# A change to a kernel

A Trainium2 kernel in Tile. Each change is traced through the code before it is run; then its result is given, and at the end why.

## The inputs

From the reference program:

~~~python
D_MODEL = 1024
BATCH = 1
SEQ = 256
DEPTH = 2
GRID_W = 64
CTX_LEN = 256
D_FF = 2816
N_SUB = 3
N_MOD = 3 * N_SUB
FFN_HALF = 0.5
NORM_EPS = 1e-6
ROPE_THETA = 10000.0
DEEP_ALPHA = (2 * DEPTH) ** 0.25
DEEP_BETA = (8 * DEPTH) ** -0.25
A_HEADS = 8
A_KV = 2
A_HD = 64
WINDOW = 128
BLOCK = 128
B_HEADS = 4
B_DK = 128
B_DV = 128
CONV_K = 5
CHUNK = 64
C_HEADS = 8
C_KV = 2
C_HD = 128
Q_BLOCK = 128
N_EVEN = (DEPTH + 1) // 2
N_ODD = DEPTH // 2
A_Q = A_HEADS * A_HD
A_KVW = A_KV * A_HD
B_QK = B_HEADS * B_DK
B_VW = B_HEADS * B_DV
B_QKV = 2 * B_QK + B_VW
AB_SIZES = (A_Q, A_KVW, A_KVW, B_QKV, B_VW, B_HEADS, B_HEADS, B_HEADS, B_HEADS)
AB_IN = A_Q + 2 * A_KVW + B_QKV + B_VW + 4 * B_HEADS
AB_OUT = A_Q + B_VW
C_IN = C_HEADS * C_HD + 2 * C_KV * C_HD
C_OUT = C_HEADS * C_HD
kernel_name = 'hybrid_dit_window_delta_axial_gqa'
_drawn_inputs = setup_inputs
def setup_inputs(seed: int = 0) -> dict:
    key = jax.random.key(seed)
    ks = jax.random.split(key, 24)
    f32 = jnp.float32
    nrm = lambda k, shape, sc: jax.random.normal(k, shape, f32) * sc
    dt = jnp.exp(jax.random.uniform(ks[13], (N_EVEN, 2, B_HEADS), f32, np.log(1e-3), np.log(1e-1)))
    return {
        'x': nrm(ks[0], (BATCH, SEQ, D_MODEL), 1.0),
        'c': nrm(ks[1], (BATCH, D_MODEL), 1.0),
        'ctx': nrm(ks[2], (BATCH, CTX_LEN, D_MODEL), 1.0),
        'c_ctx': nrm(ks[3], (D_MODEL,), 1.0),
        'ada_w': nrm(ks[4], (DEPTH, D_MODEL, N_MOD * D_MODEL), 0.5 * D_MODEL ** -0.5),
        'ada_b': nrm(ks[5], (DEPTH, N_MOD * D_MODEL), 0.02),
        'ln_g': 1.0 + nrm(ks[6], (DEPTH, N_SUB, D_MODEL), 0.02),
        'ln_b': nrm(ks[7], (DEPTH, N_SUB, D_MODEL), 0.02),
        'ffn_w_gu': nrm(ks[8], (DEPTH, 2, D_MODEL, 2 * D_FF), D_MODEL ** -0.5),
        'ffn_w_down': nrm(ks[9], (DEPTH, 2, D_FF, D_MODEL), DEEP_BETA * D_FF ** -0.5),
        'ab_w_in': nrm(ks[10], (N_EVEN, D_MODEL, AB_IN), D_MODEL ** -0.5),
        'ab_conv_w': nrm(ks[11], (N_EVEN, CONV_K, B_QKV), CONV_K ** -0.5),
        'ab_a_log': jnp.log(jax.random.uniform(ks[12], (N_EVEN, 2, B_HEADS), f32, 1.0, 16.0)),
        'ab_dt_bias': dt + jnp.log(-jnp.expm1(-dt)),
        'ab_gnorm': 1.0 + nrm(ks[14], (N_EVEN, B_DV), 0.02),
        'ab_sink': nrm(ks[15], (N_EVEN, A_HEADS), 0.5),
        'ab_w_out': nrm(ks[16], (N_EVEN, AB_OUT, D_MODEL), DEEP_BETA * AB_OUT ** -0.5),
        'c_w_in': nrm(ks[17], (N_ODD, D_MODEL, C_IN), D_MODEL ** -0.5),
        'c_q_norm': 1.0 + nrm(ks[18], (N_ODD, C_HD), 0.02),
        'c_k_norm': 1.0 + nrm(ks[19], (N_ODD, C_HD), 0.02),
        'c_w_out': nrm(ks[20], (N_ODD, C_OUT, D_MODEL), DEEP_BETA * C_OUT ** -0.5),
    }
def setup_inputs(seed=0):
    import zlib
    import numpy as np
    out = dict(_drawn_inputs(seed))
    spreads = {}
    factors = {'ctx': 5.439,
     'c_ctx': 2.86,
     'ada_b': 7.157,
     'ab_a_log': 7.827,
     'ab_dt_bias': 4.274,
     'ab_gnorm': 29.69,
     'ab_sink': 64.0,
     'c_q_norm': 25.892,
     'c_k_norm': 24.262}
    for name, (base, spread) in spreads.items():
        noise = np.random.default_rng([zlib.crc32(name.encode()), seed]).standard_normal(out[name].shape)
        drawn = base * np.exp(spread * noise) if base else spread * noise
        out[name] = __import__('jax').numpy.asarray(drawn.astype(out[name].dtype))
    for name, factor in factors.items():
        out[name] = (out[name] * factor).astype(out[name].dtype)
    return out
~~~

## The kernel

This version passes the check below. Parts that the changes do not touch are left out, as marked.

~~~python
from contextlib import ExitStack, contextmanager
import numpy as np
import concourse.bass as bass
import concourse.tile as tile
from concourse import mybir
from concourse._compat import with_exitstack
from concourse.masks import make_identity
F32 = mybir.dt.float32
F32R = mybir.dt.float32r
AF = mybir.ActivationFunctionType
ALU = mybir.AluOpType
AX = mybir.AxisListType
PSUM = bass.MemoryType.PSUM
DRAM = bass.MemoryType.DRAM
D = 1024
KD = 8
TOK = 512
LAT = 256
DFF = 2816
NFF = 22
# ... lines 21 to 28 stand in the diff
    def __init__(self, ctx, tc, io):
        self.ctx, self.tc, self.nc, self.io = ctx, tc, tc.nc, io
        pool = lambda name, bufs=1, **kw: ctx.enter_context(tc.tile_pool(name=name, bufs=bufs, **kw))
        self.pool = pool
        self.const = pool("const")
        self.res = pool("res")
        self.dram = pool("dram", space=DRAM)
        self.wr_bufs, self.ws_bufs = WR_BUFS, WS_BUFS
        self.dbg = None
# ... lines 38 to 46 stand in the diff
        return self.ps.tile([128, 512], F32, tag=tag, name=name or tag, bufs=self.ps_bufs[tag])
    def setup(self):
        nc, c, io = self.nc, self.const, self.io
        self.ident = c.tile([128, 128], F32, name="ident")
        make_identity(nc, self.ident)
        self.mhalf = c.tile([128, 16], F32, name="mhalf")
        nc.gpsimd.memset(self.mhalf, -0.5)
        self.phalf = c.tile([128, 16], F32, name="phalf")
        nc.gpsimd.memset(self.phalf, 0.5)
        self.st = c.tile([128, KD, 32], F32, name="st")
        nc.gpsimd.memset(self.st, 0.0)
        self.cols = c.tile([128, 18, KD, 2], F32, name="cols")
        self.lncol = c.tile([128, 2, 6, KD], F32, name="lncol")
        self.r = self.res.tile([128, 4, D], F32, tag="r", name="r")
        self.new_ht()
        self.gsc = self.dram.tile([6, 2, D], F32, name="gsc")
        cc = c.tile([16, 128], F32, name="cc")
        nc.sync.dma_start(out=cc[0:8], in_=io["c"].rearrange("a (k p) -> (a k) p", p=128))
        nc.sync.dma_start(out=cc[8:16], in_=io["c_ctx"].rearrange("(k p) -> k p", p=128))
        nc.scalar.activation(out=cc, in_=cc, func=AF.Silu)
        pt = self.bank("x")
        nc.tensor.transpose(out=pt[:, 0:16], in_=cc, identity=self.ident[:16, :16])
        nc.vector.tensor_copy(
            out=self.st[:, :, 0:2], in_=pt[:, 0:16].rearrange("p (j k) -> p k j", j=2)
        )
        lg = c.tile([96, 128], F32, name="lg")
        nc.scalar.dma_start(out=lg[0:48], in_=io["ln_g"].rearrange("a b (k p) -> (a b k) p", p=128))
        nc.scalar.dma_start(out=lg[48:96], in_=io["ln_b"].rearrange("a b (k p) -> (a b k) p", p=128))
        pt = self.bank("x")
        nc.tensor.transpose(out=pt[:, 0:96], in_=lg, identity=self.ident[:96, :96])
        nc.vector.tensor_copy(out=self.lncol.rearrange("p a b k -> p (a b k)"), in_=pt[:, 0:96])
    def ada_steps(self, u, startup=False):
        nc, io = self.nc, self.io
# ... lines 80 to 82 left out
        def begin():
            br = self.adp.tile([128, 512], F32, tag="br", name="br", bufs=1)
            nc.gpsimd.memset(br, 0.0)
            for g in range(4):
                l, s = ls[g // 2]
                o = s * D + (g % 2) * 512
                nc.gpsimd.dma_start(
                    out=br[32 * g:32 * g + 2, :], in_=io["ada_b"][l, o:o + 512].partition_broadcast(2)
                )
            state["br"] = br
            state["pt"] = self.bank("x", "pada")
        def step(k):
            if k == 0:
                begin()
            if startup and k >= 2 and k < 6:
                wa = self.wts.tile([128, 2048], F32, tag="wr", name="wa", bufs=self.wr_bufs)
            else:
                wa = self.adp.tile([128, 2048], F32, tag="wa", name="wa", bufs=2)
            aw = io["ada_w"]
            if ls[0][0] == ls[1][0]:
                l, s = ls[0]
                nc.sync.dma_start(out=wa, in_=aw[l, k * 128:(k + 1) * 128, s * D:s * D + 2048])
            else:
                for h, (l, s) in enumerate(ls):
                    nc.sync.dma_start(
                        out=wa[:, h * D:(h + 1) * D], in_=aw[l, k * 128:(k + 1) * 128, s * D:(s + 1) * D]
                    )
            for g in range(4):
                nc.tensor.matmul(
                    out=state["pt"][32 * g:32 * g + 32, :],
                    lhsT=self.st[:, k, :],
# ... lines 114 to 118 left out
        def end():
            rows = self.adp.tile([128, 512], F32, tag="rows", name="rows", bufs=1)
            nc.vector.tensor_tensor(out=rows, in0=state["pt"], in1=state["br"], op=ALU.add)
            if any(m % 3 != 2 for m in mats):
                pt2 = self.bank("x", "padat")
# ... lines 124 to 133 left out
            for mi, m in enumerate(mats):
# ... lines 135 to 141 left out
    def load_gate(self, sub, lat_only=False):
        nc = self.nc
        self.gate = self.row.tile([128, 2, D], F32, tag="gate", name="gate", bufs=1)
        for j in range(1 if lat_only else 2):
            nc.gpsimd.dma_start(
                out=self.gate[:, j, :], in_=self.gsc[sub, j, :].partition_broadcast(128)
            )
# ... lines 149 to 157 stand in the diff
        shift, scale = self.cols[:, m], self.cols[:, m + 1]
        A = self.const.tile([128, KD, 2], F32, tag="mA", name="mA", bufs=2)
        B = self.const.tile([128, KD, 2], F32, tag="mB", name="mB", bufs=2)
        nc.vector.tensor_scalar(out=A, in0=scale, scalar1=1.0, scalar2=None, op0=ALU.add)
        if sub == 0:
            nc.vector.tensor_copy(out=B, in_=shift)
        else:
            g = self.lncol[:, 0, sub - 1].unsqueeze(2).to_broadcast([128, KD, 2])
            b = self.lncol[:, 1, sub - 1].unsqueeze(2).to_broadcast([128, KD, 2])
            nc.vector.tensor_tensor(out=B, in0=A, in1=b, op=ALU.mult)
            nc.vector.tensor_tensor(out=B, in0=B, in1=shift, op=ALU.add)
            nc.vector.tensor_tensor(out=A, in0=A, in1=g, op=ALU.mult)
        self.mA, self.mB = A, B
    def transpose_tb(self, j):
        nc = self.nc
        t0 = j * LAT
        for k2 in range(KD // 2):
            pt = self.bank("dn", "ptr")
            for kk in range(2):
                k = 2 * k2 + kk
                for tb in range(2):
                    nc.tensor.transpose(
                        out=pt[:, kk * 256 + tb * 128:kk * 256 + tb * 128 + 128],
                        in_=self.r[:, 2 * j + tb, k * 128:(k + 1) * 128],
                        identity=self.ident,
                    )
            for kk in range(2):
                k = 2 * k2 + kk
                src = pt[:, kk * 256:(kk + 1) * 256]
                a, b = self.mA[:, k, j:j + 1], self.mB[:, k, j:j + 1]
                hi, lo = self.hi[:, k, t0:t0 + LAT], self.lo[:, k, t0:t0 + LAT]
                h32 = self.row.tile([128, LAT], F32, tag="h32", name="h32", bufs=3)
                if kk == 0:
                    nc.scalar.activation(out=hi, in_=src, func=AF.Identity, scale=a, bias=b)
                    nc.vector.tensor_scalar(out=h32, in0=src, scalar1=a, scalar2=b, op0=ALU.mult, op1=ALU.add)
                    eng = nc.gpsimd
                else:
# ... lines 195 to 201 stand in the diff
        st = self.const.tile([128, 2, 6], F32, tag="bns", name="bns", bufs=4)
        for h in range(2):
            nc.vector.bn_stats(out=st[:, h, :], in_=x[:, h * 512:(h + 1) * 512])
        mv = self.const.tile([128, 4], F32, tag="mv", name="mv", bufs=4)
        nc.vector.bn_aggr(out=mv[:, 0:2], in_=st)
        nc.vector.tensor_scalar(out=mv[:, 2:3], in0=mv[:, 1:2], scalar1=EPS, scalar2=None, op0=ALU.add)
        nc.gpsimd.tensor_tensor(out=mv[:, 3:4], in0=mv[:, 2:3], in1=self.mhalf[:, 0:1], op=ALU.pow)
# ... lines 209 to 218 stand in the diff
        t = self.wts.tile([128, 2048], F32, tag="wr", name="wr", bufs=self.wr_bufs)
        v = t[:, 0:a * b].rearrange("p (a b) -> p a b", a=a)
        (eng or self.nc.sync).dma_start(out=v, in_=src)
        return v
    def split_w(self, raw):
        a, b = raw.shape[1], raw.shape[2]
        nc = self.nc
        hi = self.wts.tile([128, 1024], F32R, tag="wh", name="wh", bufs=self.ws_bufs)
        lo = self.wts.tile([128, 1024], F32R, tag="wl", name="wl", bufs=self.ws_bufs)
        hv = hi[:, 0:a * b].rearrange("p (a b) -> p a b", a=a)
        lv = lo[:, 0:a * b].rearrange("p (a b) -> p a b", a=a)
        nc.scalar.activation(out=hv, in_=raw, func=AF.Copy)
        nc.vector.tensor_tensor(out=lv, in0=raw, in1=hv.bitcast(F32), op=ALU.subtract)
        return hv, lv
# ... lines 233 to 237 left out
    def proj(self, pt, hv, lv, rg, m=128):
        t0, t1 = rg
        for k in range(KD):
            self.mm3(
                pt[0:m, t0:t1], (hv[:, k, 0:m], lv[:, k, 0:m]),
                (self.hi[:, k, t0:t1], self.lo[:, k, t0:t1]), k == 0, k == KD - 1,
            )
    def ffn(self, sub, lat_only=False, fill=()):
        nc, io, tc = self.nc, self.io, self.tc
        l, i = sub // 3, (sub % 3) // 2
        wgu = io["ffn_w_gu"][l, i].rearrange("(k p) f -> p k f", p=128)
        wdn = io["ffn_w_down"][l, i].rearrange("(k p) f -> p k f", p=128)
        NT = LAT if lat_only else TOK
# ... lines 251 to 288 stand in the diff
            for k0 in range(0, nk, 4):
                n = min(4, nk - k0)
                raw = self.load_w(w[:, k0:k0 + n, dh * 512:(dh + 1) * 512])
                for a in range(0, n, 2):
                    b = min(a + 2, n)
# ... lines 294 to 309 stand in the diff
        rv = self.r[:, t, ds]
        tm = self.row.tile([128, 512], F32, tag="tm", name="tm", bufs=2)
        nc.vector.scalar_tensor_tensor(
# ... lines 313 to 355 stand in the diff
        nc.vector.tensor_copy(out=self.identR, in_=self.ident)
        self.maskR = c.tile([P, 2, P], F32R, name="maskR")
        self.tri = c.tile([P, 2, P], F32, name="tri")
        tmp = self.tmp("m")[:, 0:P]
        for d in range(2):
            sg = 1 if d == 0 else -1
            nc.gpsimd.memset(tmp, 0.0)
            nc.gpsimd.affine_select(
                out=tmp, in_=tmp, pattern=[[sg, P]], compare_op=ALU.is_ge, fill=-1e30, base=0, channel_multiplier=-sg,
            )
            nc.vector.tensor_copy(out=self.maskR[:, d], in_=tmp)
            nc.gpsimd.memset(self.tri[:, d], 1.0)
            nc.gpsimd.affine_select(
                out=self.tri[:, d], in_=self.tri[:, d],
                pattern=[[sg, P]], compare_op=ALU.is_ge, fill=0.0, base=0, channel_multiplier=-sg,
# ... lines 371 to 374 left out
        V = nc.vector
# ... lines 376 to 378 left out
        cw = self.tmp("m")[0:60, 0:P]
        nc.scalar.dma_start(out=cw, in_=io["ab_conv_w"][0].rearrange("j (k p) -> (j k) p", p=P))
        pt = self.bank("x", "pcw")
        nc.tensor.transpose(out=pt[:, 0:60], in_=cw, identity=self.ident[:60, :60])
        self.cw = c.tile([P, 5, 12], F32, name="cwc")
        nc.vector.tensor_copy(out=self.cw.rearrange("p j k -> p (j k)"), in_=pt[:, 0:60])
        self.hd = c.tile([P, 2, 8], F32, name="hd")
        nc.gpsimd.dma_start(out=self.hd[:, 0], in_=io["ab_a_log"][0].rearrange("d h -> (d h)").partition_broadcast(P))
        nc.gpsimd.dma_start(out=self.hd[:, 1], in_=io["ab_dt_bias"][0].rearrange("d h -> (d h)").partition_broadcast(P))
        self.gn = c.tile([P, 1], F32, name="gn")
        nc.gpsimd.dma_start(out=self.gn, in_=io["ab_gnorm"][0].rearrange("(p o) -> p o", o=1))
        self.sink = c.tile([P, 8], F32, name="sink")
# ... lines 391 to 397 stand in the diff
        return self.tp.tile([128, 512], F32, tag=tag, name=tag, bufs=self.tp_bufs[tag])
    def sm(self, shape, name):
        return self.abc.tile(shape, F32, name=name)
    def ab_gates(self, w):
        nc, P = self.nc, 128
        sm = self.sm
        raw = self.load_w(w[:, :, 2816:2832])
        hv, lv = self.split_w(raw)
        pt = self.bank("x", "pg")
        self.proj(pt, hv, lv, (0, TOK), m=16)
        gf = self.tmp("m")[0:16, :]
        nc.vector.tensor_copy(out=gf, in_=pt[0:16, :])
        pt = self.bank("x", "pgt")
        for tb in range(4):
# ... lines 412 to 416 left out
        V = nc.vector
        sh = [P, 4, 8]
        y, u, s, q, beta, g = (sm(sh, n) for n in ("gy", "gu", "gs", "gq", "beta", "gg"))
        bc = lambda v: v.unsqueeze(1).to_broadcast(sh)
        nc.scalar.activation(out=beta, in_=gt[:, :, 0:8], func=AF.Exp, scale=-1.0)
        V.tensor_tensor(out=y, in0=gt[:, :, 8:16], in1=bc(self.hd[:, 1]), op=ALU.add)
        V.scalar_tensor_tensor(out=u, in0=y, scalar=-1.0, in1=y, op0=ALU.mult, op1=ALU.min)
# ... lines 424 to 426 left out
        V.tensor_scalar(out=beta, in0=beta, scalar1=1.0, scalar2=None, op0=ALU.add)
        V.reciprocal(out=beta, in_=beta)
        V.tensor_scalar(out=s, in0=u, scalar1=2.0, scalar2=None, op0=ALU.add)
        V.reciprocal(out=s, in_=s)
        V.tensor_tensor(out=s, in0=s, in1=u, op=ALU.mult)
        V.tensor_tensor(out=u, in0=s, in1=s, op=ALU.mult)
        V.tensor_scalar(out=q, in0=u, scalar1=1.0 / 19, scalar2=None, op0=ALU.mult)
        for n in (17, 15, 13, 11, 9, 7, 5, 3):
            V.scalar_tensor_tensor(out=q, in0=q, scalar=1.0 / n, in1=u, op0=ALU.add, op1=ALU.mult)
        V.scalar_tensor_tensor(out=q, in0=q, scalar=1.0, in1=s, op0=ALU.add, op1=ALU.mult)
        V.tensor_scalar(out=y, in0=y, scalar1=0.0, scalar2=None, op0=ALU.max)
        V.scalar_tensor_tensor(out=y, in0=q, scalar=2.0, in1=y, op0=ALU.mult, op1=ALU.add)
        V.scalar_tensor_tensor(out=g, in0=y, scalar=-1.0, in1=bc(ea), op0=ALU.mult, op1=ALU.mult)
        self.beta = beta
        pt = self.bank("x", "pgc")
# ... lines 442 to 455 left out
        V.tensor_tensor(out=self.ekt, in0=gl, in1=gc, op=ALU.subtract)
# ... lines 457 to 459 left out
        V.tensor_scalar(out=self.negegc, in0=self.negegc, scalar1=-1.0, scalar2=None, op0=ALU.mult)
        self.gc = gc
        pt = self.bank("x", "pgr")
        for tb in range(4):
            nc.tensor.transpose(out=pt[0:8, tb * P:(tb + 1) * P], in_=gc[:, tb, :], identity=self.ident)
        self.gr = self.abc.tile([64, 512], F32R, name="gr")
        nc.gpsimd.memset(self.gr.bitcast(F32), 0.0)
        V.tensor_copy(out=self.gr[0:8, :], in_=pt[0:8, :])
        V.tensor_tensor(
            out=self.gr[32:40, :], in0=pt[0:8, :], in1=self.gr[0:8, :].bitcast(F32), op=ALU.subtract
        )
    def ab_conv(self, pt, ch, dst):
        nc = self.nc
        a = self.tmp("cacc")
        w = lambda j: self.cw[:, j, ch:ch + 1]
        nc.scalar.activation(out=a, in_=pt, func=AF.Copy, scale=w(2))
        av = a.rearrange("p (s t) -> p s t", s=2)
        pv = pt.rearrange("p (s t) -> p s t", s=2)
        for j in (0, 1, 3, 4):
            o = j - 2
            t0, t1 = max(0, -o), LAT - max(0, o)
            nc.vector.scalar_tensor_tensor(
                out=av[:, :, t0:t1], in0=pv[:, :, t0 + o:t1 + o], scalar=w(j), in1=av[:, :, t0:t1],
                op0=ALU.mult, op1=ALU.add,
            )
        return nc.scalar.activation(out=dst, in_=a, func=AF.Silu)
    def ab_tok(self, src, name):
        pt = self.bank("x", name)
        for tb in range(4):
# ... lines 489 to 492 left out
    def ab_ssq(self, pt, out):
        nc = self.nc
        sq = self.tmp("sq")
        nc.scalar.activation(out=sq, in_=pt, func=AF.Square)
        nc.vector.tensor_reduce(out=out, in_=sq.rearrange("p (t x) -> p t x", t=4), axis=AX.X, op=ALU.add)
    def ab_pow(self, out, in_, e, scale=None):
        nc = self.nc
        n = int(np.prod(in_.shape[1:]))
        ex = {-0.5: self.mhalf, 0.5: self.phalf}[e]
        nc.gpsimd.tensor_tensor(out=out, in0=in_, in1=ex[:, 0:n].rearrange("p (t h) -> p t h", h=in_.shape[2]), op=ALU.pow)
    def mixer_ab(self):
        nc, io, tc, P = self.nc, self.io, self.tc, 128
        V = nc.vector
        w = io["ab_w_in"][0].rearrange("(k p) f -> p k f", p=P)
        L = self.long
        self.ab_setup()
        self.ab_gates(w)
        skT = L.tile([P, 4, TOK], F32, name="skT")
        sqT = L.tile([P, 2, 4, TOK], F32, name="sqT")
        skt = L.tile([P, 4, 4, P], F32, name="skt")
        vt = L.tile([P, 4, 4, P], F32, name="vt")
        zT = L.tile([P, 4, TOK], F32, name="zT")
# ... lines 515 to 518 left out
        def chunks(c0, fn):
            for p in range(2):
                raw = self.load_w(w[:, :, c0 + 256 * p:c0 + 256 * p + 256])
                for x in range(2):
                    hv, lv = self.split_w(raw[:, :, x * P:(x + 1) * P])
                    pt = self.bank("pm", "pproj")
                    self.proj(pt, hv, lv, (0, TOK))
                    fn(2 * p + x, pt)
        def on_k(h, pt):
            silus.append(self.ab_conv(pt, 4 + h, skT[:, h, :]))
            pk = self.ab_tok(skT[:, h, :], "pkt")
            nc.scalar.activation(out=skt[:, :, h, :], in_=pk.rearrange("p (t x) -> p t x", t=4), func=AF.Copy)
            self.ab_ssq(pk, ssk[:, :, h])
        def on_q(h, pt):
            silus.append(self.ab_conv(pt, h, sqT[:, 0, h, :]))
# ... lines 534 to 536 left out
        def on_v(h, pt):
            vT = self.tmp("vT")
            silus.append(self.ab_conv(pt, 8 + h, vT))
# ... lines 540 to 545 left out
        V.tensor_scalar(out=ssk, in0=ssk, scalar1=EPS, scalar2=None, op0=ALU.add)
        self.ab_pow(rk, ssk, -0.5)
        self.ab_pow(rki, ssk, 0.5)
        V.tensor_tensor(out=rk, in0=rk, in1=rk, op=ALU.mult)
# ... lines 550 to 554 left out
        V.tensor_tensor(out=aek, in0=a2, in1=self.ekt, op=ALU.mult)
        chunks(768, on_q)
        V.tensor_scalar(out=ssq, in0=ssq, scalar1=EPS, scalar2=None, op0=ALU.add)
        self.ab_pow(rq, ssq, -0.5)
        V.tensor_scalar(out=rq, in0=rq, scalar1=float(P) ** -0.5, scalar2=None, op0=ALU.mult)
# ... lines 560 to 608 left out
        W = self.sp.tile([P, 32, 32], F32, tag="ws", name="W", bufs=2)
        X = self.sp.tile([P, 32, 32], F32, tag="ws", name="X", bufs=2)
# ... lines 611 to 625 left out
    def ab_rest_proj(self):
        nc, io, P = self.nc, self.io, 128
        V = nc.vector
# ... lines 629 to 643 left out
        kk = [self.abc.tile([P, 2, 2, P], F32, name=f"kk{i}") for i in range(1)]
# ... lines 645 to 661 left out
        for p in (2, 0, 1):
            raw = self.load_w(w[:, :, 256 * p:256 * p + 256])
            ws = [self.split_w(raw[:, 4 * x:4 * x + 4, :]) for x in range(2)]
            pts = []
# ... lines 666 to 704 left out
    def attn_a(self):
        nc, P = self.nc, 128
        V = nc.vector
        for tb in (2, 3, 0, 1):
            sl = slice(tb * P, (tb + 1) * P)
            k0 = 0 if tb < 2 else LAT
            nk = TOK - k0
            nb = nk // P
            for c in range(4):
                pO = self.bank("o", "pOa")
                for half in range(2):
# ... lines 716 to 728 left out
                    st = self.abc.tile([P, 8], F32, tag="ast", name="ast", bufs=4)
# ... lines 730 to 760 left out
    def delta_inverse(self):
        nc, P = self.nc, 128
        V = nc.vector
# ... lines 764 to 766 left out
            t = self.wts.tile([P, 4, 4, P], F32, tag="wr", name=f"Xd{d}", bufs=AB_WR)
# ... lines 768 to 775 left out
        for h in range(4):
            for d in range(2):
# ... lines 778 to 783 left out
                bt = self.tmp("xdt")
# ... lines 785 to 787 left out
                pN = self.bank("n", "pN")
# ... lines 789 to 792 left out
                N = self.tmp("N")
                nc.scalar.activation(out=N, in_=pN, func=AF.Copy)
                Z = xT
                for it in range(3):
                    pZ = self.bank("n", "pZ")
# ... lines 798 to 802 left out
                    Zn = C if it == 2 else self.tmp("Z").rearrange("p (t x) -> p t x", t=4)
                    V.tensor_tensor(
                        out=Zn, in0=xT, in1=pZ.rearrange("p (t x) -> p t x", t=4), op=ALU.subtract
                    )
                    Z = Zn
    def delta_scan(self):
        nc, P = self.nc, 128
        V = nc.vector
        hs = lambda t, h: t[:, h * P:(h + 1) * P]
        order = ((2, 3, 0, 1), (3, 2, 1, 0))
        S = [None, None]
        Sd = []
        pO, cnt = {}, {}
        zero = self.abc.tile([P, P], F32R, name="zeroR")
        V.tensor_scalar(out=zero, in0=self.ident, scalar1=0.0, scalar2=None, op0=ALU.mult)
        for s in range(4):
            for d in range(2):
                tb = order[d][s]
                sl = slice(tb * P, (tb + 1) * P)
                if tb not in pO:
                    pO[tb] = self.bank("O", f"pO{tb}")
# ... lines 824 to 831 left out
                else:
                    pk = self.bank("ks", "pks")
                    z = self.tmp("z")
                    for h in range(4):
                        nc.tensor.matmul(out=hs(pk, h), lhsT=self.skT[:, h, sl], rhs=hs(S[d], h), start=True, stop=True)
                    for h in range(4):
                        V.scalar_tensor_tensor(
                            out=hs(z, h), in0=hs(pk, h), scalar=self.negegc[:, tb, us[h]:us[h] + 1],
                            in1=self.vt[:, tb, h, :], op0=ALU.mult, op1=ALU.add,
# ... lines 841 to 846 left out
                pY = self.bank("y", "pY")
                va, vs = self.tmp("va"), self.tmp("vs")
                for h in range(4):
                    nc.tensor.matmul(out=hs(pY, h), lhsT=self.AT[:, us[h], tb, :], rhs=hs(z, h), start=True, stop=True)
                for h in range(4):
# ... lines 852 to 856 left out
                    nc.scalar.activation(
                        out=hs(va, h), in_=hs(pY, h), func=AF.Copy, scale=self.a2[:, tb, us[h]:us[h] + 1]
                    )
                if s < 3:
                    pS = self.bank("u", "pSu")
                    for h in range(4):
                        nc.tensor.matmul(out=hs(pS, h), lhsT=self.skt[:, tb, h, :], rhs=hs(vs, h), start=True, stop=True)
                    if s == 0:
                        Sd.append(self.sp.tile([P, 2, TOK], F32, tag="ws", name=f"S{d}", bufs=2))
# ... lines 866 to 868 left out
                    else:
                        for h in range(4):
                            V.scalar_tensor_tensor(
                                out=hs(Sn, h), in0=hs(S[d], h), scalar=self.egl[:, tb, us[h]:us[h] + 1],
                                in1=hs(pS, h), op0=ALU.mult, op1=ALU.add,
# ... lines 874 to 881 left out
                if cnt[tb] == 2:
                    self.delta_out(tb, pO.pop(tb))
    def delta_out(self, tb, pO):
        nc, P = self.nc, 128
        V = nc.vector
        sl = slice(tb * P, (tb + 1) * P)
        p3 = pO.rearrange("p (h x) -> p h x", h=4)
        sq = self.tmp("o")
        nc.scalar.activation(out=sq, in_=pO, func=AF.Square)
        st = self.abc.tile([P, 3, 4], F32, tag="dst", name="dst", bufs=2)
        V.tensor_reduce(out=st[:, 0], in_=sq.rearrange("p (h x) -> p h x", h=4), axis=AX.X, op=ALU.add)
        rq = self.rq[:, tb, :]
        V.tensor_tensor(out=st[:, 1], in0=rq, in1=rq, op=ALU.mult)
        V.tensor_tensor(out=st[:, 0], in0=st[:, 0], in1=st[:, 1], op=ALU.mult)
        V.tensor_scalar(out=st[:, 0], in0=st[:, 0], scalar1=1.0 / P, scalar2=EPS, op0=ALU.mult, op1=ALU.add)
        nc.gpsimd.tensor_tensor(out=st[:, 1], in0=st[:, 0], in1=self.mhalf[:, 0:4], op=ALU.pow)
        V.tensor_tensor(out=st[:, 2], in0=st[:, 1], in1=rq, op=ALU.mult)
        o = self.tmp("o")
        V.tensor_tensor(
            out=o.rearrange("p (h x) -> p h x", h=4), in0=p3, in1=st[:, 2].unsqueeze(2).to_broadcast([P, 4, P]),
            op=ALU.mult,
        )
        pt = self.bank("ks", "pOT")
        for h in range(4):
            nc.tensor.transpose(out=pt[:, h * P:(h + 1) * P], in_=o[:, h * P:(h + 1) * P], identity=self.ident)
        z = self.tmp("o")
# ... lines 908 to 910 left out
        nc.scalar.activation(out=z, in_=z, func=AF.Silu)
        o2 = self.tmp("o")
        V.scalar_tensor_tensor(out=o2, in0=pt, scalar=self.gn, in1=z, op0=ALU.mult, op1=ALU.mult)
        nc.scalar.activation(
            out=self.hi[:, 4:8, sl], in_=o2.rearrange("p (h x) -> p h x", h=4), func=AF.Copy
        )
        V.tensor_tensor(
            out=self.lo[:, 4:8, sl], in0=o2.rearrange("p (h x) -> p h x", h=4),
            in1=self.hi[:, 4:8, sl].bitcast(F32), op=ALU.subtract,
        )
    def ab_phase(self, sub=1):
        tc, nc, io = self.tc, self.nc, self.io
        P = 128
        self.xs = self.dram.tile([P, 4, D], F32, name="xs")
        self.scr_out = self.dram.tile([8, 4, 4, 32, 32], F32, name="scr_out")
        self.scr_in = self.dram.tile([8, 4, 4, 32, 32], F32, name="scr_in")
# ... lines 927 to 934 stand in the diff
            self.new_ht()
            with self.psum(s=3, p=2, o=1, n=2), self.temps(pexp=2, pT=2, xdt=1, N=2, Z=2):
                self.attn_a()
                self.delta_inverse()
# ... lines 939 to 952 stand in the diff
            self.tc.add_manual_dep(
                ins, o.ins.name,
                mybir.DependencyInfo(mybir.DependencyClass.NoSync, mybir.DependencyReason.DATA),
                reason="activation table order",
            )
    def mixer_c(self):
        nc, io, P = self.nc, self.io, 128
        V = nc.vector
        w = io["c_w_in"][0].rearrange("(k p) f -> p k f", p=P)
        L = self.long
        qT = L.tile([P, 8, LAT], F32, name="qT")
        kT = L.tile([P, 2, TOK], F32, name="kT")
        vt = L.tile([P, 4, 2, P], F32, name="vtok")
        gam = L.tile([P, 2, P], F32, name="gam")
        nc.gpsimd.dma_start(out=gam[:, 0], in_=io["c_q_norm"][0].partition_broadcast(P))
        nc.gpsimd.dma_start(out=gam[:, 1], in_=io["c_k_norm"][0].partition_broadcast(P))
        rope = L.tile([P, 2, 2, 64], F32, name="ropec")
        nc.gpsimd.dma_start(out=rope, in_=io["rope_c"].rearrange("(t p) c f -> p t c f", p=P))
        def norm_rot(pt, tb, which):
            p3 = pt[:, 0:256].rearrange("p (h x) -> p h x", h=2)
            st = L.tile([P, 3, 2], F32, tag="cst", name="cst", bufs=4)
            sq = self.tmp("csq")[:, 0:256]
            nc.scalar.activation(out=sq, in_=pt[:, 0:256], func=AF.Square)
            V.tensor_reduce(out=st[:, 0], in_=sq.rearrange("p (h x) -> p h x", h=2), axis=AX.X, op=ALU.add)
            V.tensor_scalar(out=st[:, 1], in0=st[:, 0], scalar1=1.0 / P, scalar2=EPS, op0=ALU.mult, op1=ALU.add)
            nc.gpsimd.tensor_tensor(out=st[:, 2], in0=st[:, 1], in1=self.mhalf[:, 0:2], op=ALU.pow)
            x = self.tmp("cx")
            xn = x[:, 0:256].rearrange("p (h x) -> p h x", h=2)
            V.tensor_tensor(out=xn, in0=p3, in1=st[:, 2].unsqueeze(2).to_broadcast([P, 2, P]), op=ALU.mult)
# ... lines 982 to 987 left out
            t = self.tmp("ct")
            t1, t2, t3, t4 = (t[:, 128 * i:128 * i + 128].rearrange("p (h x) -> p h x", h=2) for i in range(4))
            x1, x2 = xn[:, :, 0:64], xn[:, :, 64:128]
            V.tensor_tensor(out=t1, in0=x1, in1=co, op=ALU.mult)
            V.tensor_tensor(out=t2, in0=x2, in1=si, op=ALU.mult)
            V.tensor_tensor(out=t3, in0=x1, in1=si, op=ALU.mult)
            V.tensor_tensor(out=t4, in0=x2, in1=co, op=ALU.mult)
# ... lines 995 to 1001 stand in the diff
            pts = []
            for tb in range(ntb):
                sl = slice(tb * P, (tb + 1) * P)
                pts.append(self.bank("pm", "pct"))
                for k in range(KD):
                    hv, lv = ws[k // 4]
                    self.mm3(
                        pts[tb][:, 0:256], (self.hi[:, k, sl], self.lo[:, k, sl]),
                        (hv[:, k % 4, :], lv[:, k % 4, :]), k == 0, k == KD - 1,
                    )
                if p == 5:
                    nc.scalar.activation(
                        out=vt[:, tb].rearrange("p h x -> p (h x)"), in_=pts[tb][:, 0:256], func=AF.Copy
                    )
                    continue
                o = norm_rot(pts[tb], tb, 1 if p == 4 else 0)
                pT = self.bank("x", "pcT")
# ... lines 1019 to 1024 left out
        for h in range(8):
            kv = h // 4
            for tb in range(2):
                sl = slice(tb * P, (tb + 1) * P)
                s = self.bank("s", "pSc")
                nc.tensor.matmul(out=s, lhsT=qT[:, h, sl], rhs=kT[:, kv, :], start=True, stop=True)
                st = L.tile([P, 4], F32, tag="cst2", name="cst2", bufs=4)
                V.tensor_reduce(out=st[:, 0:1], in_=s, axis=AX.X, op=ALU.max)
                V.tensor_scalar(out=st[:, 1:2], in0=st[:, 0:1], scalar1=-sc, scalar2=None, op0=ALU.mult)
                pe = self.tmp("cpe")
                nc.scalar.activation(out=pe, in_=s, func=AF.Exp, scale=sc, bias=st[:, 1:2], accum_out=st[:, 2:3])
                V.reciprocal(out=st[:, 3:4], in_=st[:, 2:3])
                V.tensor_scalar(out=pe, in0=pe, scalar1=st[:, 3:4], scalar2=None, op0=ALU.mult)
                pP = self.bank("p", "pcP")
                for b in range(4):
                    nc.tensor.transpose(out=pP[:, b * P:(b + 1) * P], in_=pe[:, b * P:(b + 1) * P], identity=self.ident)
                pT = self.tmp("cpT")
                nc.scalar.activation(out=pT, in_=pP, func=AF.Copy)
                pO = self.bank("o", "pcO")
                for b in range(4):
                    nc.tensor.matmul(
                        out=pO[:, 0:P], lhsT=vt[:, b, kv, :], rhs=pT[:, b * P:(b + 1) * P], start=(b == 0), stop=(b == 3)
                    )
# ... lines 1048 to 1062 stand in the diff
    def pre():
        b.setup()
        b.load_x()
        for f in ada(0, True):
            f()
# ... lines 1068 to 1079 stand in the diff
]
def rope_table(head_dim):
    n = head_dim // 4
    inv = np.float32(10000.0) ** (-np.arange(n, dtype=np.float32) / np.float32(n))
    t = np.arange(LAT)
    ang = np.concatenate(
# ... lines 1086 to 1088 left out
def kernel(**inputs):
    import concourse.bacc as bacc
    from concourse.bass_utils import run_bass_kernel_spmd
    nc = bacc.Bacc("TRN2", target_bir_lowering=False, num_devices=1)
    arrays, io = {}, {}
    data = {name: np.ascontiguousarray(inputs[name]) for name in INS}
    data["rope_a"] = rope_table(64)
    data["rope_c"] = rope_table(128)
    for name, a in data.items():
# ... lines 1098 to 1104 stand in the diff
~~~

## The check

Each version is built for the chip and then run in the instruction-level simulator with its race detector on. The run must end, and the outputs must be finite and agree with the reference within bounds. A version can fail by a data race, a semaphore race, a deadlock, NaN or inf, wrong values, a read of memory that it has not written, or a refusal by the build. The simulator fills memory that was never written with NaN and refuses most reads of bytes that still belong to an earlier tile. Tile gives a tile its slot at its first write; tiles of one tag take their slots in the order in which the code first writes them, while other ready work may be reordered; a deadlock over slots is found when the kernel is built.

## Change 1, to the kernel above

~~~diff
--- before.py
+++ after.py
@@ -21,8 +21,8 @@
 HFF = 11
 EPS = 1e-6
 ALPHA = 4.0 ** 0.25
-WR_BUFS = 3
-WS_BUFS = 4
+WR_BUFS = 2
+WS_BUFS = 6
 AB_WR = 2
 AB_WS = 2
 class Backbone:
@@ -38,9 +38,11 @@
     def new_ht(self):
         self.hi = self.res.tile([128, KD, TOK], F32R, tag="hthi", name="ht_hi")
         self.lo = self.res.tile([128, KD, TOK], F32R, tag="htlo", name="ht_lo")
+    def phase_pool(self, name):
+        return self.tc.tile_pool(name=name, bufs=1, reuse_waits="tile")
     @contextmanager
     def psum(self, **bufs):
-        with self.tc.tile_pool(name="ps", bufs=1, space=PSUM) as self.ps:
+        with self.tc.tile_pool(name="ps", bufs=1, space=PSUM, reuse_waits="tile") as self.ps:
             self.ps_bufs = bufs
             yield
     def bank(self, tag, name=None):
@@ -149,9 +151,10 @@
     def load_ln(self, sub):
         nc, io = self.nc, self.io
         l, s = divmod(sub, 3)
-        self.lnr = self.row.tile([128, 2, D], F32, tag="lnr", name="lnr", bufs=1)
-        nc.gpsimd.dma_start(out=self.lnr[:, 0, :], in_=io["ln_g"][l, s].partition_broadcast(128))
-        nc.gpsimd.dma_start(out=self.lnr[:, 1, :], in_=io["ln_b"][l, s].partition_broadcast(128))
+        self.lnr = self.row.tile([128, 2, D], F32, tag="gate", name="lnr", bufs=1)
+        for i, n in enumerate(("ln_g", "ln_b")):
+            d = nc.gpsimd.dma_start(out=self.lnr[:, i, :], in_=io[n][l, s].partition_broadcast(128))
+            self.after(d, [self.last_add])
     def mod_cols(self, sub):
         nc = self.nc
         m = 3 * sub
@@ -195,7 +198,9 @@
                     nc.scalar.activation(out=h32, in_=src, func=AF.Identity, scale=a, bias=b)
                     nc.vector.tensor_copy(out=hi, in_=h32)
                     eng = nc.vector
-                eng.tensor_tensor(out=lo, in0=h32, in1=hi.bitcast(F32), op=ALU.subtract)
+                ins = eng.tensor_tensor(out=lo, in0=h32, in1=hi.bitcast(F32), op=ALU.subtract)
+                last = ins if kk == 0 else last
+        return last
     def norm_tb(self, tb):
         nc = self.nc
         x = self.r[:, tb, :]
@@ -209,10 +214,11 @@
         nc.vector.tensor_scalar(
             out=x, in0=x, scalar1=mv[:, 0:1], scalar2=mv[:, 3:4], op0=ALU.subtract, op1=ALU.mult
         )
-    def affine_tb(self, tb):
+    def affine_tb(self, tb, after):
         nc = self.nc
         x = self.r[:, tb, :]
-        nc.gpsimd.tensor_tensor(out=x, in0=x, in1=self.lnr[:, 0, :], op=ALU.mult)
+        i = nc.gpsimd.tensor_tensor(out=x, in0=x, in1=self.lnr[:, 0, :], op=ALU.mult)
+        self.after(i, [after])
         nc.gpsimd.tensor_tensor(out=x, in0=x, in1=self.lnr[:, 1, :], op=ALU.add)
     def load_w(self, src, eng=None):
         a, b = src.shape[1], src.shape[2]
@@ -251,38 +257,46 @@
         fill = list(fill)
         fp = self.fp
         raws = {}
-        for half in range(2):
-            h_hi = fp.tile([128, HFF, NT], F32R, tag="hhi", name="hhi")
-            h_lo = fp.tile([128, HFF, NT], F32R, tag="hlo", name="hlo")
-            for c in range(HFF):
-                ch = half * HFF + c
-                p = ch // 2
-                if p not in raws:
-                    raws = {p: [self.load_w(wgu[:, :, o + 256 * p:o + 256 * p + 256]) for o in (0, DFF)]}
-                cc = (ch % 2) * 128
-                ranges = [(0, LAT), (LAT, TOK)] if ch < 1 and not lat_only else [(0, NT)]
-                ws = [self.split_w(raws[p][q][:, :, cc:cc + 128]) for q in range(2)]
-                pts = [self.bank("gu", f"pgu{q}") for q in range(2)]
+        def weights(ch):
+            p = ch // 2
+            if p not in raws:
+                raws.clear()
+                raws[p] = [self.load_w(wgu[:, :, o + 256 * p:o + 256 * p + 256]) for o in (0, DFF)]
+            cc = (ch % 2) * 128
+            return [self.split_w(raws[p][q][:, :, cc:cc + 128]) for q in range(2)]
+        def evac(c, pts):
+            sg = fp.tile([128, NT], F32, tag="sg", name="sg", bufs=2)
+            nc.scalar.activation(out=sg, in_=pts[0][:, :NT], func=AF.Silu)
+            nc.vector.tensor_tensor(out=sg, in0=sg, in1=pts[1][:, :NT], op=ALU.mult)
+            nc.scalar.activation(out=h_hi[:, c, :], in_=sg, func=AF.Copy)
+            nc.vector.tensor_tensor(out=h_lo[:, c, :], in0=sg, in1=h_hi[:, c, :].bitcast(F32), op=ALU.subtract)
+            for _ in range(2):
+                if fill:
+                    fill.pop(0)()
+        parts = ((0, 8), (8, 16), (16, 22))
+        for n, (c0, c1) in enumerate(parts):
+            h_hi = fp.tile([128, 8, NT], F32R, tag="hhi", name="hhi")
+            h_lo = fp.tile([128, 8, NT], F32R, tag="hlo", name="hlo")
+            c = c0
+            while c < c1:
+                chs = [c]
+                ranges = [(0, LAT), (LAT, TOK)] if c == 0 and not lat_only else [(0, NT)]
+                ws = [weights(ch) for ch in chs]
+                pts = [[self.bank("gu", f"pgu{q}") for q in range(2)] for ch in chs]
                 for rg in ranges:
-                    for q in range(2):
-                        self.proj(pts[q], ws[q][0], ws[q][1], rg)
-                sg = fp.tile([128, NT], F32, tag="sg", name="sg", bufs=2)
-                nc.scalar.activation(out=sg, in_=pts[0][:, :NT], func=AF.Silu)
-                nc.vector.tensor_tensor(out=sg, in0=sg, in1=pts[1][:, :NT], op=ALU.mult)
-                nc.scalar.activation(out=h_hi[:, c, :], in_=sg, func=AF.Copy)
-                nc.vector.tensor_tensor(
-                    out=h_lo[:, c, :], in0=sg, in1=h_hi[:, c, :].bitcast(F32), op=ALU.subtract
-                )
-                for _ in range(2):
-                    if fill:
-                        fill.pop(0)()
-            if half == 0:
+                    for x in range(len(chs)):
+                        for q in range(2):
+                            self.proj(pts[x][q], ws[x][q][0], ws[x][q][1], rg)
+                for x, ch in enumerate(chs):
+                    evac(ch - c0, pts[x])
+                c += len(chs)
+            if n == 0:
                 self.load_gate(sub, lat_only)
-            self.down(
-                wdn[:, half * HFF:(half + 1) * HFF, :], h_hi, h_lo, 0.5, half == 0, NT // 128, half == 1
-            )
-    def down(self, w, h_hi, h_lo, mul, first, ntb, last):
+            rest = self.down(wdn[:, c0:c1, :], h_hi, h_lo, 0.5, n == 0, NT // 128, n == len(parts) - 1)
+        return rest
+    def down(self, w, h_hi, h_lo, mul, first, ntb, last, kord=None):
         nk = w.shape[1]
+        rest = []
         for dh in range(2):
             pts = [self.bank("dn", f"pdn{t}") for t in range(ntb)]
             ws = []
@@ -294,16 +308,21 @@
                     hv, lv = self.split_w(raw[:, a:b, :])
                     ws += [(hv[:, x, :], lv[:, x, :]) for x in range(b - a)]
             order = [(kc, t) for kc in range(nk) for t in range(ntb)]
-            if last and dh == 1 and ntb == 4:
-                cut = nk - 5
-                order = [(kc, t) for kc in range(cut) for t in range(4)]
-                order += [(kc, t) for kc in range(cut, nk) for t in range(2)]
-                order += [(kc, t) for kc in range(cut, nk) for t in (2, 3)]
+            if last and dh == 1:
+                cut, g = nk - 5, max(ntb // 2, 1)
+                order = [(kc, t) for kc in range(cut) for t in range(ntb)]
+                for t0 in range(0, ntb, g):
+                    order += [(kc, t) for kc in range(cut, nk) for t in range(t0, t0 + g)]
             for kc, t in order:
                 sl = slice(t * 128, (t + 1) * 128)
                 self.mm3(pts[t], (h_hi[:, kc, sl], h_lo[:, kc, sl]), ws[kc], kc == 0, kc == nk - 1)
             for t in range(ntb):
-                self.add_y(pts[t], t, dh, mul, first)
+                f = lambda t=t, pt=pts[t], dh=dh: self.add_y(pt, t, dh, mul, first)
+                if last and dh == 1 and t >= 2:
+                    rest.append(f)
+                else:
+                    f()
+        return rest
     def add_y(self, pt, t, dh, mul, first):
         nc = self.nc
         ds = slice(dh * 512, (dh + 1) * 512)
@@ -313,43 +332,60 @@
             out=tm, in0=pt, scalar=mul, in1=self.gate[:, t // 2, ds], op0=ALU.mult, op1=ALU.mult
         )
         if first:
-            nc.vector.scalar_tensor_tensor(out=rv, in0=rv, scalar=ALPHA, in1=tm, op0=ALU.mult, op1=ALU.add)
+            self.last_add = nc.vector.scalar_tensor_tensor(
+                out=rv, in0=rv, scalar=ALPHA, in1=tm, op0=ALU.mult, op1=ALU.add
+            )
         else:
-            nc.vector.tensor_tensor(out=rv, in0=rv, in1=tm, op=ALU.add)
+            self.last_add = nc.vector.tensor_tensor(out=rv, in0=rv, in1=tm, op=ALU.add)
     def load_x(self):
         nc, io = self.nc, self.io
         nc.scalar.dma_start(out=self.r[:, 0:2, :], in_=io["x"][0].rearrange("(t p) d -> p t d", p=128))
         nc.scalar.dma_start(out=self.r[:, 2:4, :], in_=io["ctx"][0].rearrange("(t p) d -> p t d", p=128))
-    def boundary(self, sub, streams=(0, 1)):
-        self.load_ln(sub)
+    def boundary(self, sub, rest=(), streams=(0, 1), affine=(0, 1), fill=()):
         self.mod_cols(sub + 1)
         for j in streams:
+            if j == 1:
+                for f in fill:
+                    f()
+                for f in rest:
+                    f()
             for tb in (2 * j, 2 * j + 1):
                 self.norm_tb(tb)
-            self.transpose_tb(j)
-        for j in streams:
+            last = self.transpose_tb(j)
+        self.load_ln(sub)
+        for j in affine:
             for tb in (2 * j, 2 * j + 1):
-                self.affine_tb(tb)
+                self.affine_tb(tb, last)
     def finish(self, sub, out):
         nc = self.nc
+        V = nc.vector
         self.load_ln(sub)
         for tb in range(2):
-            self.norm_tb(tb)
             x = self.r[:, tb, :]
-            nc.vector.tensor_tensor(out=x, in0=x, in1=self.lnr[:, 0, :], op=ALU.mult)
-            nc.vector.tensor_tensor(out=x, in0=x, in1=self.lnr[:, 1, :], op=ALU.add)
-            nc.sync.dma_start(out=out[0, tb * 128:(tb + 1) * 128, :], in_=x)
+            st = self.const.tile([128, 2, 6], F32, tag="bns", name="bns", bufs=4)
+            for h in range(2):
+                V.bn_stats(out=st[:, h, :], in_=x[:, h * 512:(h + 1) * 512])
+            mv = self.const.tile([128, 4], F32, tag="mv", name="mv", bufs=4)
+            V.bn_aggr(out=mv[:, 0:2], in_=st)
+            V.tensor_scalar(out=mv[:, 2:3], in0=mv[:, 1:2], scalar1=EPS, scalar2=None, op0=ALU.add)
+            nc.gpsimd.tensor_tensor(out=mv[:, 3:4], in0=mv[:, 2:3], in1=self.mhalf[:, 0:1], op=ALU.pow)
+            V.scalar_tensor_tensor(
+                out=x, in0=x, scalar=mv[:, 0:1], in1=self.lnr[:, 0, :], op0=ALU.subtract, op1=ALU.mult
+            )
+            for h in range(2):
+                xh = x[:, h * 512:(h + 1) * 512]
+                V.scalar_tensor_tensor(
+                    out=xh, in0=xh, scalar=mv[:, 3:4], in1=self.lnr[:, 1, h * 512:(h + 1) * 512],
+                    op0=ALU.mult, op1=ALU.add,
+                )
+                nc.sync.dma_start(out=out[0, tb * 128:(tb + 1) * 128, h * 512:(h + 1) * 512], in_=xh)
     def ffn_phase(self, sub, fill=(), lat_only=False, pre=None, post=None):
-        tc = self.tc
-        with tc.tile_pool(name=f"wts{sub}", bufs=1) as self.wts, tc.tile_pool(
-            name=f"row{sub}", bufs=1
-        ) as self.row, tc.tile_pool(name=f"ada{sub}", bufs=1) as self.adp, tc.tile_pool(
-            name=f"ffn{sub}", bufs=1
-        ) as self.fp, self.psum(gu=3, x=1, dn=4):
+        with self.phase_pool("wts") as self.wts, self.phase_pool("ada") as self.adp, \
+                self.phase_pool("ffn") as self.fp, self.phase_pool("row") as self.row, \
+                self.psum(gu=3, x=1, dn=4):
             if pre:
                 pre()
-            self.ffn(sub, lat_only, fill)
-            post()
+            post(self.ffn(sub, lat_only, fill))
     def ab_setup(self):
         nc, io, c, P = self.nc, self.io, self.abc, 128
         self.identR = c.tile([P, P], F32R, name="identR")
@@ -391,7 +427,7 @@
         nc.gpsimd.dma_start(out=self.sink, in_=io["ab_sink"][0].partition_broadcast(P))
     @contextmanager
     def temps(self, **bufs):
-        with self.tc.tile_pool(name="tmp", bufs=1) as self.tp:
+        with self.phase_pool("tmp") as self.tp:
             self.tp_bufs = bufs
             yield
     def tmp(self, tag):
@@ -927,8 +963,8 @@
         self.zscr = self.dram.tile([4, P, TOK], F32, name="zscr")
         nc.sync.dma_start(out=self.xs, in_=self.r)
         self.wr_bufs, self.ws_bufs = AB_WR, AB_WS
-        with tc.tile_pool(name="abw", bufs=1) as self.wts, tc.tile_pool(name="abl", bufs=1) as self.long, \
-                tc.tile_pool(name="abc", bufs=1) as self.abc, tc.tile_pool(name="abs", bufs=1) as self.sp:
+        with self.phase_pool("abw") as self.wts, self.phase_pool("abl") as self.long, \
+                self.phase_pool("abc") as self.abc, self.phase_pool("abs") as self.sp:
             with self.psum(pm=2, x=2, g=1, q=1, r=2), self.temps(cacc=2, sq=1, vT=1, eg=1, E=2, sT=1, m=2):
                 self.mixer_ab()
                 self.ab_rest_proj()
@@ -939,14 +975,14 @@
             with self.psum(O=2, ks=2, y=2, u=2), self.temps(z=2, va=2, vs=2, o=3):
                 self.delta_scan()
         self.wr_bufs, self.ws_bufs = WR_BUFS, WS_BUFS
-        with tc.tile_pool(name="aow", bufs=1) as self.wts, tc.tile_pool(name="aor", bufs=1) as self.row, \
+        with self.phase_pool("aow") as self.wts, self.phase_pool("aor") as self.row, \
                 self.psum(gu=3, x=1, dn=4):
             self.r = self.res.tile([P, 4, D], F32, tag="r", name="r")
             nc.sync.dma_start(out=self.r, in_=self.xs)
             self.load_gate(sub)
-            self.down(io["ab_w_out"][0].rearrange("(k p) f -> p k f", p=P), self.hi, self.lo, 1.0, True, 4, True)
+            rest = self.down(io["ab_w_out"][0].rearrange("(k p) f -> p k f", p=P), self.hi, self.lo, 1.0, True, 4, True)
             self.new_ht()
-            self.boundary(sub)
+            self.boundary(sub, rest)
     def after(self, inst, others):
         ins = inst.ins
         for o in others:
@@ -995,7 +1031,7 @@
             V.tensor_tensor(out=ov[:, :, 0:64], in0=t1, in1=t2, op=ALU.subtract)
             V.tensor_tensor(out=ov[:, :, 64:128], in0=t3, in1=t4, op=ALU.add)
             return o
-        for p in (4, 5, 0, 1, 2, 3):
+        for p in (0, 1, 2, 3, 4, 5):
             ntb = 2 if p < 4 else 4
             raw = self.load_w(w[:, :, 256 * p:256 * p + 256])
             ws = [self.split_w(raw[:, 4 * x:4 * x + 4, :]) for x in range(2)]
@@ -1048,15 +1084,15 @@
                 self.split_o(h, sl, pO[:, 0:P])
     def c_phase(self, sub=4):
         tc, io = self.tc, self.io
-        with tc.tile_pool(name="cw", bufs=1) as self.wts, tc.tile_pool(name="cl", bufs=1) as self.long, \
+        with self.phase_pool("cw") as self.wts, self.phase_pool("cl") as self.long, \
                 self.temps(csq=2, cx=3, ct=2, cpe=3, cpT=3), self.psum(pm=2, x=1, s=2, p=2, o=1):
             self.mixer_c()
-        with tc.tile_pool(name="cow", bufs=1) as self.wts, tc.tile_pool(name="cor", bufs=1) as self.row, \
+        with self.phase_pool("cow") as self.wts, self.phase_pool("cor") as self.row, \
                 self.psum(gu=3, x=1, dn=4):
             self.load_gate(sub, True)
             self.down(io["c_w_out"][0].rearrange("(k p) f -> p k f", p=128), self.hi, self.lo, 1.0, True, 2, True)
             self.new_ht()
-            self.boundary(sub, (0,))
+            self.boundary(sub, streams=(0,), affine=(0,))
 def build(ctx, tc, io, out):
     b = Backbone(ctx, tc, io)
     ada = b.ada_steps
@@ -1068,12 +1104,12 @@
         b.mod_cols(0)
         for j in (0, 1):
             b.transpose_tb(j)
-    b.ffn_phase(0, fill=ada(1) + ada(2) + ada(3) + ada(4), pre=pre, post=lambda: b.boundary(0))
+    b.ffn_phase(0, fill=ada(1) + ada(2) + ada(3) + ada(4), pre=pre, post=lambda r: b.boundary(0, r))
     b.ab_phase()
-    b.ffn_phase(2, fill=ada(5) + ada(6), post=lambda: b.boundary(2))
-    b.ffn_phase(3, fill=ada(7) + ada(8), post=lambda: b.boundary(3))
+    b.ffn_phase(2, fill=ada(5) + ada(6), post=lambda r: b.boundary(2, r))
+    b.ffn_phase(3, fill=ada(7) + ada(8), post=lambda r: b.boundary(3, r, affine=(0,)))
     b.c_phase()
-    b.ffn_phase(5, lat_only=True, post=lambda: b.finish(5, out))
+    b.ffn_phase(5, lat_only=True, post=lambda r: b.finish(5, out))
 INS = [
     "x", "c", "ctx", "c_ctx", "ada_w", "ada_b", "ln_g", "ln_b", "ffn_w_gu", "ffn_w_down", "ab_w_in", "ab_conv_w",
     "ab_a_log", "ab_dt_bias", "ab_gnorm", "ab_sink", "ab_w_out", "c_w_in", "c_q_norm", "c_k_norm", "c_w_out",
@@ -1098,7 +1134,7 @@
         arrays[f"in_{name}_dram"] = a
         io[name] = nc.dram_tensor(f"in_{name}_dram", a.shape, mybir.dt.from_np(a.dtype), kind="ExternalInput").ap()
     out = nc.dram_tensor("out_0_dram", (1, LAT, D), F32, kind="ExternalOutput").ap()
-    with tile.TileContext(nc) as tc, ExitStack() as ctx:
+    with tile.TileContext(nc, schedule_with_timeline_sim=True) as tc, ExitStack() as ctx:
         build(ctx, tc, io, out)
     r = run_bass_kernel_spmd(nc, [arrays], core_ids=[0])
     return r.results[0]["out_0_dram"]
~~~

### Trace

1. The hunks, in order.
- Constants: `WR_BUFS` 3→2, `WS_BUFS` 4→6; tags `wr`, `wh`, `wl`.
- `phase_pool` is added and `psum` changed; both pass `reuse_waits="tile"`.
- `load_ln`: `lnr` moves to tag `gate` (bufs=1); its DMAs are ordered after `self.last_add`.
- `transpose_tb` returns the last `kk == 0` subtract (GpSimd).
- `affine_tb` orders its first GpSimd op after that instruction.
- `ffn`: three parts (0,8), (8,16), (16,22); `hhi`/`hlo` become [128, 8, NT].
- `down`: last-part order is generalised; `add_y` for t ≥ 2 is deferred into `rest`; PSUM tag `dn`.
- `add_y` records `last_add`.
- `boundary`: runs `rest` at j == 1, then `load_ln`, then `affine`.
- `finish`: fused norm and affine, output in halves.
- `ffn_phase`, `temps`, `ab_phase`, `c_phase`: phase pools; `rest` is passed on.
- `mixer_c`: p order 0..5.
- `build`: `affine=(0,)` for sub 3; `kernel`: `schedule_with_timeline_sim=True`.

2. Tag `wr` with 2 slots in `ffn`. `weights(0)` loads two raws (o = 0, DFF), filling both slots. Chunks 0 and 1 split them at cc = 0 and 128. `weights(2)` has p = 1, and its loads wait only for chunk 1's splits, written earlier. Part borders 8 and 16 are even, so p = 4 and p = 8 start fresh after `down`; no raw is held across it. Last chunk 21 gives p = 10, columns 2560:2816 and 5376:5632, inside 2·DFF. Startup `wa` tiles (k = 2..5) also use `wr`; each is read by its four matmuls at once. No cycle here.

3. Tags `wh`/`wl` in `down`. With nk = 8: two raws, four splits of 2×512 = 1024 elements. With nk = 6: k0 = 0 (n = 4) and k0 = 4 (n = 2), three splits. Six slots hold either count. `h_hi[:, kc]` reads kc < nk, all written by `evac(ch - c0)`; columns 6 and 7 of the last part are never read.

4. SBUF in an FFN phase, KiB per partition, old → new: `wr` 24→16, `wh`+`wl` 32→48, `hhi`+`hlo` 44→32, `lnr` 8→0. Net −12. In `aow` and `cow` the net is −8+16−8 = 0. In `cw` it is +8, with no `ada` or `ffn` pool (52 KiB or more elsewhere) open; the visible `cl` tiles are about 22 KiB and the temps 26 KiB, about equal to the FFN phase's `ada`, `ffn` and `row`, which have shrunk to 20+36+15. The total stays below the old FFN peak.

5. The `fill` list. It is popped at most twice per chunk, at most 44 pops over 22 chunks, as before. Up to 16 pops precede `load_gate` at n == 0, against up to 22 before. Is `gsc[sub]` written by then? Unit u covers matrices 2u and 2u+1, judging by 18 matrices and units 0..8; the lines defining it are left out. Gate of sub 0 is matrix 2, in `ada(1)`, the first fill. The step list length is left out; eight `step(k)` plus `end` gives 9 or 10 entries, within 16. Sub 2 needs matrix 8 (`ada(4)`, phase 0), sub 3 matrix 11 (`ada(5)`, phase 2), sub 5 matrix 17 (`ada(8)`). All are written earlier in code.

6. Matmul order. nk = 6, ntb = 4: cut = 1, g = 2; kc 0 for t 0..3, then kc 1..5 for t 0,1, then for t 2,3. nk = 8, ntb = 2: cut = 3, g = 1. Every (kc, t) appears once, kc ascending, each t in its own bank, with start at kc == 0 and stop at nk − 1.

7. Tag `dn` with deferred readers. `dn=4`. At dh == 1 of the last part, `pdn0..3` take all four slots. `add_y` for t = 0, 1 frees two. `transpose_tb(0)` then writes four `ptr` tiles, k2 = 0..3. Does the third need a slot held by `pdn2`? Tile allocates from the tag's free slots at first write, so k2 = 2 and 3 can take the slots that k2 = 0 and 1 release after their ScalarE and VectorE reads. Those reads depend on nothing in `rest`. The `rest` ops in turn need only `pdn2/3`, `gate`, `tm` and `r[:, 2:4]`, with no transpose among their inputs. The wait graph has no cycle.

8. Deferred `add_y` values. The lambda binds `t`, `pt`, `dh`; `mul` and `first` are call-local. `self.gate`, `self.r` and `self.row` are unchanged when `rest` runs inside the same `with`. It runs before `norm_tb(2)` and `norm_tb(3)`. For ntb = 2 `rest` is empty, so the discarded returns in `c_phase` and `finish` lose nothing.

9. Tag `gate` shared with `lnr`. Both are [128, 2, D]. `load_ln` now follows every `add_y`, the only readers of `gate`, so `lnr` gets the slot on their release. Its first write is later in code than the gate's. Each phase has one gate, then one `lnr`. The manual edge goes from the last `add_y` to the DMA, the same direction as the slot wait. `last_add` is set in the same phase before each `load_ln`. With `lat_only`, `gate[:, 1]` is unwritten, but t // 2 = 0 for t < 2; `lnr` writes both rows under its own name.

10. Direction of `after`. It calls `add_manual_dep(ins, o.ins.name, ...)` with the later instruction first. The printed lines do not say which argument is ordered after the other. If `inst` is ordered after `o`, steps 9 and 11 hold. The name `after`, the reason string and the unchanged helper point to the first reading.

11. `affine_tb` after `last`. `last` is assigned at kk == 0 before `ins if kk == 0 else last` reads it at kk == 1. It is a GpSimd subtract of the last stream, needing `h32` and `hi` only. The affine writes to `r` also follow the transposes' reads of `r`, a tracked dependency. The `lnr` DMAs on the GpSimd queue are scheduled after VectorE's `last_add`, which needs no GpSimd work queued later.

12. `affine=(0,)` at sub 3. `r[:, 2:4]` stays without affine. Later readers are `down` with ntb = 2, `boundary` with `streams=(0,)`, and sub 5 with `lat_only`, all on blocks 0 and 1. The context `hi`/`lo` come from `transpose_tb(1)` with the affine folded into `mA`/`mB`.

13. `finish`. It computes (x − mean)·g, then ·rstd + b, equal to the old result up to rounding. All operands are fp32 SBUF from partition 0 on VectorE. Four DMAs cover rows 0:256 and columns 0:1024.

14. `mixer_c` order. The attention loop reads `kT` and `vt` after all six projections. The `qT`/`kT` copy lines are left out.

15. The keyword `schedule_with_timeline_sim`: the Trainium skill does not say. The builder's handling of memory reuse between phases cannot be read from the printed lines, so no fault is claimed from it.

16. Forecast. No printed line yields a fault. The riskiest new access is the holding of `pdn2` and `pdn3` across `transpose_tb(0)`, closed by `for f in rest: f()`, whose inputs do not depend on any `ptr` tile. Next is `lnr` in the gate's slot, closed by `self.load_ln(sub)` following the stream loop. The remaining risk lies in the new pool keyword. The version is expected to pass.

Verdict before the run: it passes the check (chance of passing: 70 in 100).

### Result

The version passed the check.

## Why change 1 passed

A near version deadlocked:

~~~text
DeadlockException: Deadlock detected!
Tile wr_1802 (needed by I-1803, InstDMACopy from kernel.py::227) is waiting for a slot of tag 'wr' (without tag= or offset=, a tile's tag is its name) of pool 'wts' (bufs=2); all of that tag's slots are held by wr_1717, wr_1719.
If the tiles on a line above must be live at the same time, raise bufs= for their tag or give some of them another tag.
  line 1137, in kernel: with tile.TileContext(nc, schedule_with_timeline_sim=True) as tc, ExitStack() as ctx:
~~~

From that version to this one:

~~~diff
--- before.py
+++ after.py
@@ -274,5 +274,5 @@
                 if fill:
                     fill.pop(0)()
-        parts = ((0, 8), (8, 15), (15, 22))
+        parts = ((0, 8), (8, 16), (16, 22))
         for n, (c0, c1) in enumerate(parts):
             h_hi = fp.tile([128, 8, NT], F32R, tag="hhi", name="hhi")
~~~

The tightest place is tag `wr`, cut to `WR_BUFS = 2`. `weights` loads two raws per pair `p = ch // 2`, and both stay live until the odd chunk of the pair has been split. `down` takes its `load_w` tiles from the same tag.

The rule comes from the code and the message: no pair may straddle a call to `down`. `parts = ((0, 8), (8, 16), (16, 22))` keeps it, since every border is even.

The near version had a border at 15. Chunk 14 loads p = 7 into both slots, and chunk 15 reads them only after `down`. Chunk 15's `wh`/`wl` tiles are first written after those of `down`, whose splits need a raw that has no slot. The message matches: `wr_1802` waits on tag 'wr' (bufs=2), held by `wr_1717` and `wr_1719`. These are likely the first load of `down` and the two raws of p = 7; the message does not name them so.

The kernel before the change also had an odd border: `HFF = 11` split pair p = 5 across `down`. There `WR_BUFS = 3` left one free slot for `down`.

The pass comes from the simulator; a chip run is not run.

The trace in hindsight. Step 2 decided it: even borders, so no raw is held across `down`. Step 16 ranked `pdn2`/`pdn3` riskiest; the near version failed on `wr`.

Step 4 is false twice. "about 22 KiB" for the visible `cl` tiles is 8+4+4+1+1 = 18 KiB. "about equal" is wrong: 18+26 = 44 against 20+36+15 = 71. The conclusion that it fits stands.

Steps 5 and 14 rested on left-out lines; step 10 guessed the edge direction. The pass settles, for build and simulator, the `dn` slot reuse of step 7, the fill timing of step 5 and the keywords `reuse_waits` and `schedule_with_timeline_sim`.

To carry over. When a tag's `bufs` is lowered or loop borders move, list the tiles of that tag still to be read after each border and check that a slot remains for any load of the same tag written in between.
